# A change to a kernel

A Trainium2 kernel in raw Bass. Each change is traced through the code before it is run; then its result is given, and at the end why.

## The inputs

From the reference program:

~~~python
D_MODEL = 1024
BATCH = 1
SEQ = 512
DEPTH = 2
N_EVEN = (DEPTH + 1) // 2
N_ODD = DEPTH // 2
LRU_WIDTH = D_MODEL // 2
LRU_HEADS = 8
LRU_HEAD_DIM = LRU_WIDTH // LRU_HEADS
LRU_CONV = 4
LRU_C = 8.0
LRU_MIN_RAD = 0.9
LRU_MAX_RAD = 0.999
SC_WIDTH = D_MODEL // 2
SC_CONV = 3
EVEN_IN = 2 * LRU_WIDTH + 3 * SC_WIDTH
SGU_WIDTH = D_MODEL // 2
SGU_HEADS = 8
SGU_HEAD_DIM = SGU_WIDTH // SGU_HEADS
CHUNK = 128
FOX_HEADS = 8
FOX_HEAD_DIM = 64
FOX_WIDTH = FOX_HEADS * FOX_HEAD_DIM
Q_BLOCK = 128
ODD_IN = 2 * SGU_WIDTH + 3 * FOX_WIDTH + FOX_HEADS
D_FF = 2816
FFN_CONV = 3
EPS = 1e-6
CTX_LEN = 256
GRID_W = 64
BR_W = D_MODEL // 2
N_BRANCH = 3
DA_DH = 64
DA_DV = 2 * DA_DH
DA_HEADS = BR_W // DA_DV
ROPE_BASE = 10000.0
ML_DH = 128
ML_HEADS = BR_W // ML_DH
ML_CHUNK = 64
ML_CONV = 3
NA_DH = 64
NA_HEADS = BR_W // NA_DH
NA_KH_MAX = 8
NA_KW = 16
NA_QB = 16
NA_KBW = NA_QB + NA_KW
D_IN = sum(PROJ_SIZES)
_drawn_inputs = setup_inputs
def setup_inputs(seed=0):
    out = dict(first_inputs(seed))
    for name, value in second_inputs(seed + 1).items():
        if name != "x":
            out[name + "_2"] = value
    return out
def setup_inputs(seed=0):
    import zlib
    import numpy as np
    out = dict(_drawn_inputs(seed))
    spreads = {}
    factors = {'lru_ba': 7.393,
     'lru_bx': 4.655,
     'sgu_norm': 5.226,
     'fox_bf': 4.735,
     'b_mod_2': 3.788,
     'norm_g_2': 8.0,
     'da_lam_q_2': 7.643,
     'da_lam_k_2': 4.838,
     'da_norm_g_2': 8.0,
     'ml_conv_b_2': 54.005,
     'ml_norm_g_2': 8.0,
     'na_rpb_2': 8.0,
     'final_g_2': 7.92}
    for name, (base, spread) in spreads.items():
        noise = np.random.default_rng([zlib.crc32(name.encode()), seed]).standard_normal(out[name].shape)
        drawn = base * np.exp(spread * noise) if base else spread * noise
        out[name] = jnp.asarray(drawn.astype(out[name].dtype))
    for name, factor in factors.items():
        out[name] = (out[name] * factor).astype(out[name].dtype)
    return out
~~~

## The kernel

This version passes the check below. Parts that the changes do not touch are left out, as marked.

~~~python
from contextlib import ExitStack, contextmanager
import numpy as np
import concourse.bass as bass
from concourse import mybir
F32 = mybir.dt.float32
F32R = mybir.dt.float32r
ALU = mybir.AluOpType
ACT = mybir.ActivationFunctionType
AX = mybir.AxisListType.X
P = 128
D = 1024
KT = D // P
T = 512
TC = 256
TA = T + TC
SLAB = 256
# ... lines 17 to 40 left out
NWG = 48 * (KT - 1) + P
class Stage:
    def __init__(self, kind, base, prev, evs=(), at="H", ctx=False, layer=0, nt=4, mode="", src="", g="",
                 n=0, name="", jobs=(), passes=(), split=False, first=False, final=False, step0=0, apart=False,
                 era="hybrid", mods=0, keep=False, steps=(), early=0):
        self.kind, self.base, self.prev = kind, base, prev
        self.evs, self.at, self.ctx, self.layer, self.nt = evs, at, ctx, layer, nt
# ... lines 48 to 63 left out
        self.eng, self.sem, self.n, self.reg = eng, sem, 0, None
# ... lines 65 to 81 left out
def plan_stages():
    base, out, loads = {}, [], [Stage("", {}, None)]
    def add(kind, counts, **args):
        out.append(Stage(kind, dict(base), out[-1] if out else None, **args))
        counts = {**counts, "mod": args.get("mods", 0)}
        if "it" in counts:
            out[-1].after_apart = loads[-1].apart
            loads.append(out[-1])
        for k, v in counts.items():
            base[k] = base.get(k, 0) + v
# ... lines 92 to 95 left out
    def norm(mode, src, g, ctx=False, layer=0, **kw):
        bs = (6, 7) if ctx or mode == "both" else (6,)
        early = 8 if src == "load" else 6 if ctx or g == "final_g" else 7
        add("norm", {**full(*bs), **free(*bs), "sq": 8, "ss": early - 1, "rs": len(bs),
# ... lines 100 to 104 left out
    def units(evs, at, ctx=False, layer=0, **kw):
        n = len(evs)
        add("units", {"it": n, "w8": 2 * n, **full(0, 2, n=n), **free(0, 1, 2, 3, n=n),
                      **(full(1, 3, n=n) if ctx else {}), **(free(4, 5, n=n) if ctx else {}), **splits(n, kw)},
            evs=evs, ctx=ctx, layer=layer, at=at, **kw)
    def tok(evs, nt=4, **kw):
        n = len(evs)
        add("tok", {"it": n, "w8": 2 * n, **full(*range(nt - 1), n=n), **free(*range(nt), n=n), **splits(n, kw),
                    **(full(6, 7, n=4 * n) if evs == ["av"] else {}), **(free(6, 7, n=4 * n) if evs == ["av"] else {})},
# ... lines 114 to 120 stand in the diff
    norm("H", "res", "ffn_norm0", mods=2)
    for f in range(2):
        for part, n in enumerate(PARTS):
            add("up", {"it": n, "ws": n, "w8": 2 * n, **full(0, 2, n=n), **free(0, 1, 2, 3, n=n),
                       "cb": 4 * n, "sg": 2 * n, "hid": 2 * n, "hl": KT * (part == 0)}, layer=f, n=n, step0=sum(PARTS[:part]),
                split=True, apart=True, first=part == 0)
            add("down", {"it": 2, "ws": 2, "w8": 4, **full(0, 2, n=2), **free(0, 1, 2, 3, n=2)}, layer=f,
                n=2 * n, step0=sum(PARTS[:part]), split=True, apart=True, final=part == len(PARTS) - 1,
                mods=((2, 2, 1), (1, 0, 0))[f][part])
        if f == 0:
            norm("H", "down", "mix1_norm", mods=2)
            units(["u", "q", "k"], at="H", era="odd", split=True, first=True, mods=3)
            tok(["g", "v"], era="odd", split=True, final=True, mods=2)
            add("sgu", {**full(0, 1, 2, 3), **free(0, 1, 2, 3)})
            jobs = [dict(n=4 * t + qb, t=t, qb=qb, nk=P * (qb + 1), last=qb == 3) for t in range(4) for qb in range(4)]
            add("fox", {**full(0, 2, n=8), **free(0, 2, n=8), **full(4, n=16), **free(4, n=16), **full(7, n=4),
                        **free(7, n=4)}, jobs=jobs)
            assert base["mod"] == MODS_EVEN
            units(["res", "res"], at="Y", era="odd", split=True, first=True, final=True, mods=1)
            norm("H", "res", "ffn_norm1", mods=2)
    norm("both", "down", "final_norm")
    for l in range(LAYERS):
        ctx = l == 0
        if l:
            norm("mod", "res", "norm_g", ctx=True, layer=l)
        def merge(n):
            add("merge", {"it": 4, "ws": 4, "w8": 4, **full(0, 2, n=4), **free(0, 1, 2, 3, n=4),
                          **(full(1, 3, n=4) if ctx else {}), **(free(4, 5, n=4) if ctx else {}),
                          "gate": 12 if ctx else 8}, n=n, ctx=ctx, layer=l, split=True, apart=True, first=True, keep=True)
        if ctx:
            units(["ak", "aq", "az"], at="H", ctx=True, layer=l, split=True, first=True)
        else:
            units(["ak"], at="H", ctx=True, layer=l, split=True, first=True)
            units(["aq", "az"], at="H", layer=l, split=True)
        tok(["av"], nt=6, layer=l, split=True, final=True, keep=True)
        jobs, ng = [], 0
        for h in range(4):
            for qb in range(5 if ctx else 4):
                jobs.append(dict(n=len(jobs), h=h, qb=qb, ctx=qb == 4, g=ng, last=qb >= 3))
# ... lines 160 to 164 left out
        merge(0)
        if ctx:
            units(["bk", "bq", "bo", "bz"], at="H", ctx=True, layer=l, split=True)
# ... lines 168 to 210 left out
    for i, st in enumerate(out):
# ... lines 212 to 219 left out
def build(nc, x, ctx_in, w8, wb, wm, wf_in, wg_in, params, rows, lru_w, sgu_w, sgu_b, rope, rot, nbias, vlat, out):
# ... lines 221 to 225 left out
    def sem(name):
        if name not in sems:
            sems[name] = cx.enter_context(nc.semaphore(name))
        return sems[name]
    arena_base = -(-nc.sbuf_base // 32) * 32
    ARENA = sb("ARENA", [P, AREN])
# ... lines 232 to 235 left out
    pr_base = w_base + 4 * 2 * KT * SLAB
# ... lines 237 to 304 left out
    def over(name, base, at, shape):
        return nc.alloc_sbuf_tensor_at(name, shape, F32R, offset=base + 4 * at)
# ... lines 307 to 325 left out
    WFL = over("WFL", arena_base, oy_at + NWF, [P, NWF])
    assert odd_end + 2 * KT * SLAB <= AREN
    v_at = 20 * TA
    y_at_hyb = v_at + 6 * BW + 32
    hyb_at = y_at_hyb + 4 * TA
    WLX = over("WLX", w_base, 0, [P, 2, KT * SLAB])
    WHX = over("WHX", arena_base, hyb_at, [P, 2, KT * SLAB])
    HHX = over("HHX", arena_base, hyb_at + 2 * KT * SLAB, [P, KT, TA])
# ... lines 334 to 336 left out
    YTL = over("YTL", arena_base, hyb_at - 4 * TA, [P, 4, TA])
    YTH = over("YTH", arena_base, 8 * TA, [P, 4, TA])
    WLM = over("WLM", arena_base, 12 * TA, [P, 2, KT * SLAB])
    ACCL = over("ACCL", arena_base, 0, [P, KT, TA])
    ACCH = over("ACCH", arena_base, 12 * TA + 2 * KT * SLAB, [P, KT, TA])
# ... lines 342 to 362 left out
    cv = Carve(v_at)
    VE = cv(6, 4, P + 1)
    cv = Carve(v_at)
    LI, LX, LF, A0 = (cv(TA) for _ in range(4))
    A1 = LX
    WGR = A0
    cv = Carve(y_at_hyb)
    CV = cv(2, TA)
    B0, B1 = cv(TA), cv(TA)
    M0, M1 = RST[:, 0:TA], PR[:, 0:TA]
    MJ = RST[:, TA:TA + P]
# ... lines 374 to 381 stand in the diff
    assert cv.at <= hyb_at + 2 * KT * SLAB
    def pc(name, i=0):
# ... lines 384 to 387 left out
    in_layer0 = dict(
        da_probs=n_da, da_evac=n_da, da_o=n_da, da_max=n_da, da_half=16, da_scaled=8, da_turned=8, da_rs=8, da_y=8,
        ml_m=n_ml, ml_o=n_ml, ml_div=n_ml, ml_rs=8, ml_scaled=8, ml_turned=8, ml_y=8,
        decay=sum(len(ps["blocks"]) for ps in first["mlstm"].passes), ml_rows=1, ml_l=1, ml_ac=1, ml_emc=1,
        gate_mm=2, gate_f=2, gate_cols=2, wg_hi=1, wg_lo=1, wg_loaded=16, bqk=8, cv_scaled=8, rope_loaded=32,
        rope_done=8, na_probs=2 * n_na, na_max=n_na, na_values=n_na, v_stored=16 * 8, v_blocks=16 * 7)
    def past(name, layer):
        return in_layer0[name] if layer else 0
# ... lines 396 to 399 left out
    w_ready = [sem(f"w_ready{s}") for s in range(2)]
# ... lines 401 to 426 left out
    def wait_unit(eng, st, u, b, ctx):
        if b >= 4 or (not ctx and b % 2 == 1):
            eng.wait_ge(slab_used[b - 4 if b >= 4 else b // 2], st["it"] + u + 1)
# ... lines 430 to 434 left out
        if st.kind in ("up", "down"):
# ... lines 436 to 451 left out
    def pe_mod(pe, st, n, done=0):
# ... lines 453 to 474 left out
    def act_mod(act, st, n, done=0):
        for i in range(st["mod"] + done, st["mod"] + done + n):
            act.wait_ge(mod_used, i + 1)
            wait(act, sem("mod_summed"), i)
            act.activation(MODP[:, :], PS[:, 4 + i % 2, 0:SLAB], ACT.Copy).then_inc(sem("mod_out"), 1)
# ... lines 480 to 511 left out
    def pe_first_slab(pe, st, wh, wl, hi, lo):
        pe.wait_ge(wl_ready[0], st["ws"] + 1)
        for m in range(2):
            wait_free(pe, st, m, 0)
            for k in range(KT):
# ... lines 517 to 519 left out
                pe.matmul(PS[:, m, :], wh[:, 0, c], hi[:, k, 0:T], start=k == 0, stop=False)
                pe.matmul(PS[:, m, :], wl[:, 0, c], hi[:, k, 0:T], start=False, stop=False)
        for k in range(KT):
            pe.wait_ge(hl_ready, st["hl"] + k + 1)
            for m in range(2):
                c = slice(k * SLAB + m * P, k * SLAB + m * P + P)
                mm = pe.matmul(PS[:, m, :], wh[:, 0, c], lo[:, k, 0:T], start=False, stop=k == KT - 1)
                if k == KT - 1:
                    mm.then_inc(full[m] if m == 0 or st.ctx else slab_used[0], 1)
    def pe_units(pe, st):
        mod = 0
        if st.split:
            hi, lo, wh, wl = split_bufs(st)[:4]
            ready = (hl_ready, hl_all(st) - KT + 1)
            if st.at == "ACC":
                ready = (sem("acc_lo"), KT * st.layer + 1)
# ... lines 536 to 541 stand in the diff
                    pe_fox_gates(pe, st)
                if st.after_norm and u == 0:
                    pe_first_slab(pe, st, wh, wl, hi, lo)
# ... lines 545 to 554 stand in the diff
                if mod < st.mods:
                    pe_mod(pe, st, 1, mod)
                    mod += 1
    def pe_tok(pe, st):
        hi, lo, wh, wl, _ = split_bufs(st)
        for u in range(len(st.evs)):
            for s in range(2):
                pe.wait_ge(wl_ready[s], st["ws"] + u + 1)
                for t in range(st.nt):
# ... lines 564 to 566 left out
                    for k in range(4):
                        c = slice(k * BW, (k + 1) * BW)
                        xh, xl = hi[:, 4 * s + k, tt], lo[:, 4 * s + k, tt]
# ... lines 570 to 574 left out
                    elif s == 1:
                        mm.then_inc(full[t], 1)
                    if st.evs[u] == "av" and 6 * s + t < 8:
# ... lines 578 to 589 left out
    def pe_split_unit(pe, st, u, hi, lo, ready, kb=KT, slots=(0, 1)):
        for s in slots:
            pe.wait_ge(wl_ready[s], u + (st["ws"] + 1))
            for m in range(2):
                b = 2 * s + m
                wait_free(pe, st, b, u)
                for k in range(kb):
                    if s == slots[0] and m == 0:
                        pe.wait_ge(ready[0], ready[1] + k)
                    c = slice(k * SLAB + m * P, k * SLAB + m * P + P)
                    pe.matmul(PS[:, b, :], WH[:, s, c], hi(k), start=k == 0, stop=False)
                    pe.matmul(PS[:, b, :], WH[:, s, c], lo(k), start=False, stop=False)
                    mm = pe.matmul(PS[:, b, :], WL[:, s, c], hi(k), start=False, stop=k == kb - 1)
                mm.then_inc(slab_used[s] if m == 1 else full[b], 1)
    def pe_split_unit_x(pe, st, u, hi, lo, ready, kb=KT, slots=(0, 1), parts=((0, T), (T, TA))):
        _, _, wh, wl, _ = split_bufs(st)
        for s in slots:
            pe.wait_ge(wl_ready[s], u + (st["ws"] + 1))
            for t0, t1 in parts[:1 + st.ctx]:
                for m in range(2):
                    b = 2 * s + m if t0 == 0 else 4 + s
                    if t0 == 0 or m == 0:
                        wait_free(pe, st, b, u)
                    dst = PS[:, b, :] if t0 == 0 else PS[:, b, m * TC:(m + 1) * TC]
                    for k in range(kb):
                        if s == slots[0] and m == 0 and t0 == 0:
                            pe.wait_ge(ready[0], ready[1] + k)
                        c = slice(k * SLAB + m * P, k * SLAB + m * P + P)
                        pe.matmul(dst, wh[:, s, c], hi[:, k, t0:t1], start=k == 0, stop=False)
                        pe.matmul(dst, wh[:, s, c], lo[:, k, t0:t1], start=False, stop=False)
                        mm = pe.matmul(dst, wl[:, s, c], hi[:, k, t0:t1], start=False, stop=k == kb - 1)
                    last = m == 1 and (t0 == T or not st.ctx)
                    if t0 == 0:
                        mm.then_inc(slab_used[s] if last else full[b], 1)
                    elif last:
                        mm.then_inc(slab_used[s], 1)
    def pe_up(pe, st):
        def unit(i, slots=(0, 1)):
# ... lines 628 to 636 left out
    def pe_down(pe, st):
# ... lines 638 to 640 left out
        ready = st["hid"] - st.n + 1
# ... lines 642 to 644 left out
        for ks in (range(st.n - 2), range(st.n - 2, st.n)):
            for m in range(2):
                if ks[0] == 0:
                    wait_free(pe, st, m, 0)
                for k in ks:
                    if m == 0:
                        pe.wait_ge(hid_lo, ready + k)
# ... lines 652 to 658 left out
        pe_split_unit(pe, st, 0, tile_of(HIDH), tile_of(HIDL), (hid_lo, ready), kb=st.n, slots=(1,))
# ... lines 660 to 662 left out
        pe_split_unit(pe, st, 1, tile_of(HIDH), tile_of(HIDL), (hid_lo, ready), kb=st.n)
# ... lines 664 to 755 left out
    def pe_da(pe, st):
        ly, jobs = st.layer, st.jobs
        nj = len(jobs)
        def scores(j):
            n, h, p = j["n"], j["h"], 3 * (j["n"] % 2)
            wait_free(pe, st, p, n // 2)
            lo, hi = slice(0, 64), slice(64, 128)
# ... lines 763 to 779 left out
        def transposes(j):
# ... lines 781 to 784 left out
            wait(pe, sem("da_y"), past("da_y", ly) + outs)
# ... lines 786 to 830 left out
        ly = st.layer
# ... lines 832 to 896 left out
    def pe_merge(pe, st):
        with pe.Fori(0, 4) as i:
            pe_split_unit_x(pe, st, i, HHX, HL, (hl_ready, hl_all(st) - KT + 1), KT, (0,))
            pe_split_unit_x(pe, st, i, YTH, YTL, (sem("y_lo"), 4 * merge_no(st) + 1), 4, (1,))
    def merge_no(st):
        return 3 * st.layer + st.n
    def wait_y(pe, st):
        if st.n == 1:
            pe.wait_ge(sem("ml_y"), past("ml_y", st.layer) + (8 if st.ctx else 4))
        elif st.n == 0:
            pe.wait_ge(sem("da_y"), past("da_y", st.layer) + (8 if st.ctx else 4))
# ... lines 908 to 910 left out
    def pe_gates(pe, st):
        ly = st.layer
        pe.wait_ge(sem("wg_lo"), past("wg_lo", ly) + 1)
        for b, t0, t1 in ((6, 0, T), (7, T, TA)):
            wait_free(pe, st, b, 0)
            for k in range(KT):
                w = slice(48 * k, 48 * k + P)
                dst = PS[:, b, 0:t1 - t0]
                pe.matmul(dst, WGH[:, w], HHX[:, k, t0:t1], start=k == 0, stop=False)
                pe.matmul(dst, WGH[:, w], HL[:, k, t0:t1], start=False, stop=False)
                mm = pe.matmul(dst, WGL[:, w], HHX[:, k, t0:t1], start=False, stop=k == KT - 1)
            mm.then_inc(sem("gate_mm"), 1)
    def pe_gate_cols(pe, st):
        ly = st.layer
# ... lines 925 to 932 left out
        ly, passes = st.layer, st.passes
# ... lines 934 to 984 left out
    def act_norm(act, own, st):
# ... lines 986 to 1021 left out
        if nxt:
            hi = split_bufs(nxt)[0]
            for k in range(KT):
                act.wait_ge(h_ready, st["hr"] + k + 1)
                if st.mode in ("mod", "both"):
                    ins = act.activation(hi[:, k, 0:T], H[:, k, 0:T], ACT.Identity, bias=MODT[:, st.layer, k, 0:1])
                else:
                    ins = act.activation(hi[:, k, :], H[:, k, 0:T], ACT.Copy)
# ... lines 1030 to 1054 left out
    def act_ctxsum(act, own):
        act.wait_ge(sem("ctx_ms"), 1)
        act.preload_act_table_set("natural_log_exp_and_others")
# ... lines 1058 to 1064 stand in the diff
        own.link(act.activation(NSP[:, 0, :], lam, ACT.Abs))
        act.activation(NSP[:, 1, :], NSP[:, 0, :], ACT.Exp, scale=-1.0).then_inc(sem("lru_e"), 1)
        act.wait_ge(sem("lru_1e"), 1)
        act.activation(NSP[:, 3, :], NSP[:, 2, :], ACT.Ln).then_inc(sem("lru_ln"), 1)
    def act_units(act, own, st):
        if st.first and st.at != "Y":
            act_split_first(act, st)
        if st.norm_next:
            assert st.mods < len(st.evs)
        for u, ev in enumerate(st.evs):
            if ev == "u":
                act.wait_ge(sem("wf_loaded"), 16)
                act.activation(WFH[:, :], WFR, ACT.Copy).then_inc(sem("wf_hi"), 1)
                for r, v, c in ((slice(64, 128), FQ[64:128, 0:8:2, :], 64), (slice(0, 64), FQ[0:64, 1:8:2, :], 1)):
                    one = IDENT[r, c:c + 8:2].unsqueeze(2).broadcast_to([64, 4, T])
                    act.activation(v, one, ACT.Copy).then_inc(sem("fox_ones"), 1)
                for dst, src in ((FIDENT, IDENT), (FCAUS, MCAUS)):
                    act.activation(dst[:, :], src[:, :], ACT.Copy).then_inc(sem("fox_mask"), 1)
# ... lines 1083 to 1091 left out
            elif ev in ("ga", "u"):
# ... lines 1093 to 1098 left out
            elif ev in ("az", "cz", "bo"):
# ... lines 1100 to 1111 left out
            elif ev == "bz":
# ... lines 1113 to 1121 left out
            elif ev in ("bq", "bk"):
                dst, c0 = (Q, 0) if ev == "bq" else (K, 4)
                n0 = conv_no(st, u)
# ... lines 1125 to 1135 stand in the diff
                                         bias=pc("ml_conv", w + 3), scale=pc("ml_conv", w + 1))
                    if st.ctx:
                        c = 4 + m // 2
# ... lines 1139 to 1146 left out
                    elif st.ctx:
# ... lines 1148 to 1153 left out
            elif ev == "bp":
                for m in range(4):
                    act.wait_ge(freed[m], st["free", m] + u + 1)
                    act.activation(YH[:, 4 + m, :], Y[:, 4 + m, :], ACT.Copy).then_inc(sem("y8_hi"), 1)
                    if m % 2:
                        act_split(act, st, u + 1, m // 2)
            elif go_split(st, u):
# ... lines 1161 to 1163 left out
            if ev == "vb":
                act.wait_ge(sem("y_ready"), 4)
                for k in range(4):
                    act.activation(YH[:, k, :], Y[:, k, :], ACT.Copy).then_inc(sem("y8_hi"), 1)
# ... lines 1168 to 1171 left out
    def conv_no(st, u):
        if st.layer == 0:
            return 4 * u
        return 0 if st.evs[u] == "bk" else 4
    def act_tok(act, own, st):
        for u, ev in enumerate(st.evs):
# ... lines 1178 to 1187 left out
        if st.evs[0] == "g":
# ... lines 1189 to 1193 left out
    def wait_tok(eng, st, u, t):
        if t == st.nt - 1:
            eng.wait_ge(slab_used[1], st["it"] + u + 1)
        else:
            eng.wait_ge(full[t], st["full", t] + u + 1)
    def act_lru(act, own, st):
        for m in range(4):
            for g in range(2):
                b = (2 * m + g) % 4
# ... lines 1203 to 1208 stand in the diff
            act.activation(AG[:, m, :], RG[:, m, :], ACT.Exp, scale=NSP[:, 6, m:m + 1])
            act.activation(TH[:, m, :], RG[:, m, :], ACT.Tanh, scale=NSP[:, 7, m:m + 1]).then_inc(sem("lru_a"), 1)
# ... lines 1211 to 1213 left out
    def slab_size(st, s, last=False):
        return 4 * SLAB if st.kind == "merge" and s == 1 and not last else KT * SLAB
    def act_split(act, st, u, s, last=False):
        act.wait_ge(w_ready[s], (u + (st["it"] + 1)) * 16)
        wait(act, slab_used[s], u + st["it"])
        dst = split_bufs(st)[2]
        n = slab_size(st, s, last)
        act.activation(dst[:, s, 0:n], W[:, s, 0:n], ACT.Copy).then_inc(wh_ready[s], 1)
    def act_split_first(act, st):
        dst, _, _, _, n = split_bufs(st)
        if st.kind == "merge":
# ... lines 1225 to 1227 left out
        for k in range(KT if not (st.after_norm or st.keep) else 0):
            act.wait_ge(h_ready, st["hr"] - KT + k + 1)
            act.activation(dst[:, k, :], H[:, k, 0:n], ACT.Copy).then_inc(hh_ready, 1)
        if st.kind == "merge":
            n = TA if st.ctx else T
            for k in range(4):
                act.activation(YTH[:, k, 0:n], YT[:, k, 0:n], ACT.Copy).then_inc(sem("y_hi"), 1)
        act_split(act, st, 0, 1)
    def act_up(act, own, st):
# ... lines 1237 to 1240 left out
        with act.Fori(0, st.n) as i:
# ... lines 1242 to 1252 left out
            for m in range(2):
                act.wait_ge(hidden, i * 2 + (st["hid"] + m + 1))
                act.activation(HIDH[:, bass.ds(i * (2 * T) + m * T, T)],
                               ARENA[:, bass.ds(i * (2 * T) + (KT + m) * T, T)], ACT.Copy).then_inc(hid_hi, 1)
    def act_down(act, own, st):
# ... lines 1258 to 1272 left out
        own.link(act.activation(lz, lz, ACT.Exp, scale=-1.0))
        act.activation(lz, lz, ACT.Ln, bias=1.0).then_inc(sem("fox_l"), 1)
    SCALE = 0.125
    def act_fox(act, own, st):
# ... lines 1277 to 1286 left out
        def evac(j):
            n, nk = j["n"], j["nk"]
            act.wait_ge(full[4], st["full", 4] + n + 1)
            act.activation(FAT[:, n % 2, :].rearrange("p (a b) -> p a b", a=2)[:, :, 0:nk], PS[:, 4:6, 0:nk],
                           ACT.Copy).then_inc(freed[4], 1)
        def split(k):
            if k >= 4:
                act.wait_ge(freed[7], st["free", 7] + k - 3)
            act.activation(HHOY[:, k, :], OY[:, k, :], ACT.Copy).then_inc(hh_ready, 1)
# ... lines 1296 to 1311 left out
    def act_da(act, own, st):
        ly, jobs = st.layer, st.jobs
# ... lines 1314 to 1324 left out
        def evac(j):
# ... lines 1326 to 1328 left out
            act.activation(at[:, 0:T], PS[:, 6, :], ACT.Copy).then_inc(freed[6], 1)
            if not j["ctx"]:
                nl = sum(not i["ctx"] for i in jobs[:n])
                act.wait_ge(full[7], st["full", 7] + nl + 1)
                act.activation(at[:, T:TA], PS[:, 7, 0:TC], ACT.Copy).then_inc(freed[7], 1)
# ... lines 1334 to 1356 left out
    def act_na(act, own, st):
        ly, steps = st.layer, st.steps
# ... lines 1359 to 1368 left out
        def evac(e):
            if e["s"]:
                act.wait_ge(sem("na_values"), past("na_values", ly) + e["s"])
            for hh in range(2):
                act.wait_ge(full[4 + hh], st["full", 4 + hh] + e["s"] + 1)
                act.activation(NAT[:, hh, :], PS[:, 4 + hh, :], ACT.Copy).then_inc(freed[4 + hh], 1)
# ... lines 1375 to 1380 left out
    def act_merge(act, own, st):
# ... lines 1382 to 1389 left out
        def sums(ks):
            b, w = (5, TA) if st.ctx else (3, T)
            for k in ks:
                act.wait_ge(freed[b], st["free", b] + k // 2 + 1)
                act.activation(ACCH[:, k, 0:w], ACC[:, k, 0:w], ACT.Copy).then_inc(sem("acc_hi"), 1)
# ... lines 1395 to 1400 stand in the diff
        if st.n == 2:
            sums((6, 7))
        act_split(act, st, 4, 1, True)
    def act_gates(act, own, st):
# ... lines 1405 to 1411 stand in the diff
        own.link(act.activation(LF[0:8, :], LF[0:8, :], ACT.Exp, scale=-1.0))
        act.activation(LF[0:8, :], LF[0:8, :], ACT.Ln, bias=1.0).then_inc(sem("ml_l"), 1)
    def act_mlstm(act, own, st):
        ly, passes = st.layer, st.passes
# ... lines 1416 to 1464 left out
    def dve_norm(dve, own, st):
# ... lines 1466 to 1488 left out
        for k in range(KT):
            dst, g = X[:, k, :], pc(st.g, k)
            if st.mode == "mod":
                dst, g = H[:, k, 0:T], MG[:, k, 0:1]
            elif st.mode == "both":
                dst, g = H[:, k, 0:T], SMALL[:, 64 + k:65 + k]
            elif st.mode == "H":
# ... lines 1496 to 1498 left out
        for k in range(KT if nxt else 0):
            hi, lo = split_bufs(nxt)[:2]
            dve.wait_ge(hh_ready, nxt["hl"] + k + 1)
            if st.mode in ("mod", "both"):
                ins = dve.scalar_tensor_tensor(out=lo[:, k, 0:T], in0=H[:, k, 0:T], scalar=MODT[:, st.layer, k, 0:1],
                                               in1=hi[:, k, 0:T].bitcast(F32), op0=ALU.add, op1=ALU.subtract)
            else:
                ins = dve.tensor_tensor(lo[:, k, 0:T], H[:, k, 0:T], hi[:, k, :].bitcast(F32), ALU.subtract)
# ... lines 1507 to 1521 left out
    def dve_ctx(dve, ly):
# ... lines 1523 to 1525 left out
        for k in range(KT):
            dve.wait_ge(sem("ctx_hi"), KT * ly + k + 1)
            dve.scalar_tensor_tensor(out=HL[:, k, T:TA], in0=H[:, k, T:TA], scalar=MODT[:, ly, k, 1:2],
                                     in1=HHX[:, k, T:TA].bitcast(F32), op0=ALU.add,
                                     op1=ALU.subtract).then_inc(sem("ctx_lo"), 1)
    def dve_ctxsq(dve, own):
# ... lines 1532 to 1534 left out
        g0 = PCOL["final_norm"]
        own.link(dve.tensor_tensor(SMALL[:, 64:64 + KT], MG[:, :, 0], PC[:, g0:g0 + KT], ALU.mult))
        for k in range(1, KT):
# ... lines 1538 to 1544 stand in the diff
                          ALU.add).then_inc(sem("lam_sum"), 1)
        dve.wait_ge(sem("lam_exp"), 1)
        for l in range(LAYERS):
            init = 0.8 - 0.6 * float(np.exp(-0.3 * l))
            own.link(dve.tensor_tensor(LAM[:, l, 0:1], SMALL[:, 61 + 2 * l:62 + 2 * l],
                                       SMALL[:, 60 + 2 * l:61 + 2 * l], ALU.subtract))
            own.mark(dve.tensor_scalar(LAM[:, l, 1:2], LAM[:, l, 0:1], -init, None, ALU.add))
            own.mark(dve.tensor_scalar(DAG[:, l:l + 1], pc("da_g", l), 1.0 - init, None, ALU.mult))
        lam = PC[:, PCOL["lru_lambda"]:PCOL["lru_lambda"] + 4]
        tiny = 1e-30
        dve.wait_ge(sem("lru_e"), 1)
        dve.tensor_scalar(NSP[:, 2, :], NSP[:, 1, :], 1.0, None, ALU.add).then_inc(sem("lru_1e"), 1)
        dve.wait_ge(sem("lru_1e"), 1)
        own.link(dve.tensor_scalar(NSP[:, 4, :], NSP[:, 2, :], -1.0, tiny, ALU.add, ALU.add))
        own.link(dve.reciprocal(NSP[:, 4, :], NSP[:, 4, :]))
        dve.wait_ge(sem("lru_ln"), 1)
        own.link(dve.tensor_scalar(NSP[:, 5, :], NSP[:, 3, :], tiny, None, ALU.add))
        own.link(dve.tensor_tensor(NSP[:, 5, :], NSP[:, 5, :], NSP[:, 4, :], ALU.mult))
        own.link(dve.tensor_tensor(NSP[:, 5, :], NSP[:, 5, :], NSP[:, 1, :], ALU.mult))
        own.link(dve.tensor_scalar(NSP[:, 4, :], lam, -1.0, 0.0, ALU.mult, ALU.max))
        own.link(dve.tensor_tensor(NSP[:, 5, :], NSP[:, 5, :], NSP[:, 4, :], ALU.add))
        own.mark(dve.tensor_scalar(NSP[:, 6, :], NSP[:, 5, :], -8.0, None, ALU.mult))
        dve.tensor_scalar(NSP[:, 7, :], NSP[:, 5, :], 8.0, None, ALU.mult).then_inc(sem("lru_sp"), 1)
    def dve_y_low(dve, k):
        dve.wait_ge(sem("y8_hi"), k + 1)
        dve.tensor_tensor(YL[:, k, :], Y[:, k, :], YH[:, k, :].bitcast(F32), ALU.subtract).then_inc(sem("y8_lo"), 1)
    def dve_units(dve, own, st):
        if st.first and st.at != "Y":
            dve_split_first(dve, st)
        for u, ev in enumerate(st.evs):
# ... lines 1575 to 1586 left out
            elif ev == "cp":
# ... lines 1588 to 1592 left out
            elif ev == "u":
                dve.wait_ge(sem("wf_hi"), 1)
                dve.tensor_tensor(WFL[:, :], WFR, WFH[:, :].bitcast(F32), ALU.subtract).then_inc(sem("wf_lo"), 1)
# ... lines 1596 to 1666 left out
            elif ev in ("aq", "ak", "cq", "ck"):
# ... lines 1668 to 1683 left out
            elif ev == "bz":
# ... lines 1685 to 1700 left out
                        dve_split(dve, st, u + 1, s)
            elif ev in ("bq", "bk"):
# ... lines 1703 to 1715 stand in the diff
                    parts = [(0, T, PS[:, m, :])]
                    if st.ctx:
# ... lines 1718 to 1736 left out
    def dve_tok(dve, own, st):
        for u, ev in enumerate(st.evs):
# ... lines 1739 to 1754 left out
            else:
# ... lines 1756 to 1769 left out
                if ev == "bv":
                    own.wait()
# ... lines 1772 to 1777 stand in the diff
            dve.scalar_tensor_tensor(out=TH[:, m, :], in0=HS[:, m, :], scalar=1.0, in1=TH[:, m, :],
                                     op0=ALU.add, op1=ALU.mult).then_inc(sem("lru_t"), 1)
# ... lines 1780 to 1787 left out
    def dve_split(dve, st, u, s, last=False):
        dve.wait_ge(wh_ready[s], u + (st["ws"] + 1))
        _, _, hi, lo, _ = split_bufs(st)
        if last:
            lo = WLX
        n = slab_size(st, s, last)
        dve.tensor_tensor(lo[:, s, 0:n], W[:, s, 0:n], hi[:, s, 0:n].bitcast(F32),
                          ALU.subtract).then_inc(wl_ready[s], 1)
    def dve_split_first(dve, st):
        hi, lo, _, _, n = split_bufs(st)
        if not st.after_norm:
            dve_split(dve, st, 0, 0)
        for k in range(0 if st.after_norm or st.keep else KT):
            dve.wait_ge(hh_ready, st["hl"] + k + 1)
            dve.tensor_tensor(lo[:, k, 0:n], H[:, k, 0:n], hi[:, k, :].bitcast(F32),
                              ALU.subtract).then_inc(hl_ready, 1)
        if st.kind == "merge":
            n = TA if st.ctx else T
            for k in range(4):
                dve.wait_ge(sem("y_hi"), 4 * merge_no(st) + k + 1)
                dve.tensor_tensor(YTL[:, k, 0:n], YT[:, k, 0:n], YTH[:, k, 0:n].bitcast(F32),
                                  ALU.subtract).then_inc(sem("y_lo"), 1)
        dve_split(dve, st, 0, 1)
    def dve_up(dve, own, st):
# ... lines 1812 to 1820 left out
        with own.loop(st.n, 4) as i:
# ... lines 1822 to 1835 left out
            for m in range(2):
                at = bass.ds(i * (2 * T) + m * T, T)
                dve.wait_ge(hid_hi, i * 2 + (st["hid"] + m + 1))
                dve.tensor_tensor(HIDL[:, at], ARENA[:, bass.ds(i * (2 * T) + (KT + m) * T, T)],
                                  HIDH[:, at].bitcast(F32), ALU.subtract).then_inc(hid_lo, 1)
# ... lines 1841 to 1867 left out
    def dve_fox(dve, own, st):
# ... lines 1869 to 1891 left out
        def low(k):
            dve.wait_ge(hh_ready, st.split_next["hl"] + k + 1)
            dve.tensor_tensor(OYL[:, k, :], OY[:, k, :], HHOY[:, k, :].bitcast(F32),
                              ALU.subtract).then_inc(hl_ready, 1)
# ... lines 1896 to 1913 left out
    def dve_da(dve, own, st):
        ly, jobs = st.layer, st.jobs
# ... lines 1916 to 1957 left out
        def post(j):
            c0, c1 = (T, TA) if j["ctx"] else (0, T)
            dve.wait_ge(sem("da_turned"), past("da_turned", ly) + j["g"] + 1)
            dve.scalar_tensor_tensor(out=YT[:, j["h"], c0:c1], in0=PS[:, 6, 0:c1 - c0],
                                     scalar=DAG[:, ly:ly + 1], in1=Z[:, j["h"], c0:c1], op0=ALU.mult,
                                     op1=ALU.mult).then_inc(sem("da_y"), 1)
# ... lines 1964 to 1977 left out
        ly, steps = st.layer, st.steps
# ... lines 1979 to 2027 left out
    def dve_merge(dve, own, st):
# ... lines 2029 to 2046 left out
        def sums(ks):
            w = TA if st.ctx else T
            for k in ks:
                dve.wait_ge(sem("acc_hi"), KT * st.layer + k + 1)
                dve.tensor_tensor(ACCL[:, k, 0:w], ACC[:, k, 0:w], ACCH[:, k, 0:w].bitcast(F32),
                                  ALU.subtract).then_inc(sem("acc_lo"), 1)
        per = 0 if st.n == 0 else 2 + st.ctx
# ... lines 2054 to 2059 stand in the diff
        if st.n == 2:
            sums((6, 7))
        dve_split(dve, st, 4, 1, True)
    def dve_gates(dve, own, st):
        ly = st.layer
        bi, bf = (PC[0:8, PCOL[n] + ly:PCOL[n] + ly + 1] for n in ("gate_bi", "gate_bf"))
        for i, (b, t0, t1) in enumerate(((6, 0, T), (7, T, TA))):
            dve.wait_ge(sem("gate_f"), past("gate_f", ly) + i + 1)
            own.mark(dve.tensor_scalar(LI[0:8, t0:t1], PS[0:8, b, 0:t1 - t0], bi, None, ALU.add))
        zero = M0[0:8, :]
        own.mark(dve.memset(zero, 0.0))
        dve.wait_ge(sem("ml_l"), past("ml_l", ly) + 1)
        own.link(dve.tensor_scalar(LX[0:8, :], LX[0:8, :], bf, 0.0, ALU.add, ALU.min))
        own.link(dve.tensor_tensor(LF[0:8, :], LX[0:8, :], LF[0:8, :], ALU.subtract))
        seams = (((slice(T, TA), slice(0, T)), TA - 1),
                 ((slice(TA - 1, T - 1, -1), slice(T - 1, None, -1)), T))
        for b_, (parts, seam) in zip((B0, B1), seams):
            for i, p_ in enumerate(parts):
                init = 0.0 if i == 0 else b_[0:8, seam:seam + 1]
                own.link(dve.tensor_tensor_scan(b_[0:8, p_], LF[0:8, p_], zero[:, p_], init, ALU.add, ALU.add))
        for b_, a_ in ((B0, A0), (B1, A1)):
            own.mark(dve.tensor_tensor(a_[0:8, :], LI[0:8, :], b_[0:8, :], ALU.subtract))
        own.wait()
        for b_, a_, m_, (parts, seam) in zip((B0, B1), (A0, A1), (M0, M1), seams):
            for i, p_ in enumerate(parts):
                init = 0.0 if i == 0 else m_[0:8, seam:seam + 1]
                own.link(dve.tensor_tensor_scan(m_[0:8, p_], a_[0:8, p_], a_[0:8, p_], init, ALU.max, ALU.max))
        own.link(dve.tensor_tensor(B0[0:8, :], B0[0:8, :], M0[0:8, :], ALU.add))
        dve.tensor_tensor(B1[0:8, :], B1[0:8, :], M1[0:8, :], ALU.add).then_inc(sem("ml_rows"), 1)
    def dve_mlstm(dve, own, st):
        dve.wait_ge(sem("masks"), 3)
        ly, passes = st.layer, st.passes
# ... lines 2092 to 2161 left out
    def sp_slabs(sp, st, n, sources):
        peel = st["it"] == 0 or st.apart != st.after_apart
        def pair(i):
            for s, (src, size) in enumerate(sources(i)):
                if st.after_apart if isinstance(i, int) and i == 0 else st.apart:
                    sp.wait_ge(wl_ready[s], i + st["ws"])
                else:
                    wait(sp, slab_used[s], i + st["it"])
                sp.dma_start(W[:, s, 0:size], src.rearrange("a p n -> p (a n)")).then_inc(w_ready[s], 16)
        repeat(sp, n, peel, pair)
    def sp_stage(sp, st):
# ... lines 2173 to 2181 stand in the diff
            sp_slabs(sp, st, st.n, both8)
        elif st.kind == "down":
            for u in range(2):
                for s in range(2):
                    sp.wait_ge(wl_ready[s], u + st["ws"])
                    sp.dma_start(W[:, s, 0:st.n * SLAB],
                                 w8[st["w8"] + 2 * u + s, :, 0:st.n * SLAB]).then_inc(w_ready[s], 16)
        elif st.kind == "merge":
            sp_slabs(sp, st, 4, lambda i: [
                (w8[bass.ds(i + st["w8"], 1), :, :], S8),
                (wb[bass.ds(i + (12 * st.layer + 4 * st.n), 1), :, :], 4 * SLAB)])
        elif st.kind == "store":
            for k in range(2, KT + 1, 2):
                sp.wait_ge(x_normed, st["xn"] - KT + k)
                sp.dma_start(out[:, k - 2:k, :], X[:, k - 2:k, :]).then_inc(sem("stored"), 16)
            sp.wait_ge(sem("stored"), 16 * 4)
# ... lines 2198 to 2207 stand in the diff
    block = blocks.enter_context(nc.Block())
    @block.sync
    def _(sp):
        for half in range(2):
            sp.dma_start(X[:, 4 * half:4 * half + 4, :],
                         x[:, 4 * half:4 * half + 4, :]).then_inc(x_loaded[half], 16)
        sp.dma_start(PC[:, :], params).then_inc(loaded, 16)
        for st in stages:
            sp_stage(sp, st)
            if st.kind == "units" and st.evs[0] == "xa":
                sp.dma_start(PR[:, :], rows).then_inc(sem("rows_loaded"), 16)
    @block.gpsimd
    def _(pool):
# ... lines 2221 to 2241 left out
        pool.wait_ge(w_ready[1], 16)
        for i in range(2):
            pool.dma_start(mod_slab(i), wm[i, :, :, :]).then_inc(mod_loaded[i], 16)
        for st in stages:
            if st.kind == "units" and st.evs[0] == "u":
# ... lines 2247 to 2250 left out
                pool.wait_ge(sem("sgu_loaded"), 32)
                pool.affine_select(out=WT[:, :, :], in_=WT[:, :, :], compare_op=ALU.is_ge, fill=0.0, base=0,
# ... lines 2253 to 2258 stand in the diff
                for half in range(2):
                    pool.dma_start(XC[:, 4 * half:4 * half + 4, :],
                                   ctx_in[:, 4 * half:4 * half + 4, :]).then_inc(ctx_loaded, 16)
            if st.kind == "norm" and st.mode == "both":
# ... lines 2263 to 2269 left out
            if st.kind == "units" and st.evs[0] == "u":
# ... lines 2271 to 2275 left out
                        sem("fox_pad"), 1)
            if st.kind == "units" and st.evs[0] == "ak":
# ... lines 2278 to 2283 stand in the diff
                ly = st.layer
                for t in range(4):
# ... lines 2286 to 2295 left out
            if st.kind == "na":
                ly, steps = st.layer, st.steps
                for s in range(2):
                    pool.wait_ge(slab_used[s], st["it"])
# ... lines 2300 to 2305 left out
    def _(act):
        own = Own(act, sem("act_step"))
        for st in stages:
            if st.kind in SCALAR:
                SCALAR[st.kind](act, own, st)
    @block.vector
    def _(dve):
        own = Own(dve, sem("dve_step"))
        dve.memset(PS[:, 4:6, 0:SLAB], 0.0).then_inc(sem("mod_zero"), 1)
        for st in stages:
            if st.kind in VECTOR:
                VECTOR[st.kind](dve, own, st)
    @block.tensor
    def _(pe):
        pe.wait_ge(consts, 8)
        for st in stages:
            if st.kind == "lru":
# ... lines 2323 to 2327 left out
def _lay_out(a):
# ... lines 2329 to 2340 left out
    hyb.update(cq=h1, ck=h1 + 512, cv=h1 + 1024, cz=h1 + 1536)
# ... lines 2342 to 2344 left out
    for st in plan_stages():
        if st.kind in ("units", "tok"):
# ... lines 2347 to 2416 left out
    for v, (q0, k0) in enumerate(((0, 0), (16, 8), (48, 32))):
        for qb in range(2):
            for qc in range(8):
                c = q0 + 8 * qb + qc
                lo = min(max(c - 8, 0), 48)
# ... lines 2422 to 2457 left out
~~~

## The check

Each version is built for the chip and then run in the instruction-level simulator with its race detector on. The run must end, and the outputs must be finite and agree with the reference within bounds. A version can fail by a data race, a semaphore race, a deadlock, NaN or inf, wrong values, a read of memory that it has not written, or a refusal by the build. The simulator fills memory that was never written with NaN and refuses most reads of bytes that still belong to an earlier tile.

## Change 1, to the kernel above

~~~diff
--- before.py
+++ after.py
@@ -114,7 +114,6 @@
             evs=evs, nt=nt, **kw)
     norm("H", "load", "mix0_norm")
     units(["xa", "ga"], at="H", era="even", split=True, first=True, mods=2)
-    add("prep", {})
     add("lru", {**full(0, 1, 2, 3, n=2), **free(0, 1, 2, 3, n=2)})
     units(["cp", "vb", "bp"], at="H", era="even", split=True, mods=3)
     units(["res", "res"], at="Y", era="even", split=True, final=True, mods=1)
@@ -374,8 +373,8 @@
     AC = RST[:, TA + P:TA + P + 96].rearrange("p (a b) -> p a b", a=12)
     NAC = MCAUS[:, 0:96].rearrange("p (a b) -> p a b", a=12)
     EMC = PR[:, 2 * NWG:2 * NWG + 96].rearrange("p (a b) -> p a b", a=12)
-    WGH = over("WGH", pr_base, 0, [P, NWG])
-    WGL = over("WGL", pr_base, NWG, [P, NWG])
+    WGH = over("WGH", arena_base, v_at, [P, NWG])
+    WGL = over("WGL", arena_base, v_at + TA, [P, NWG])
     cv = Carve(scratch)
     DM, ZM = cv(2, T), cv(2, T)
     HB = cv(2, TA)
@@ -536,6 +535,8 @@
             elif st.at == "Y" and not st.first:
                 ready = (sem("y8_lo"), 1)
             for u, ev in enumerate(st.evs):
+                if ev == "bk":
+                    pe_gates(pe, st)
                 if ev == "bz":
                     pe_gate_cols(pe, st)
                 if ev == "q":
@@ -545,10 +546,6 @@
                     if st.ctx:
                         pe.wait_ge(sem("ctx_lo"), KT * (st.layer + 1))
                         pe_split_unit_x(pe, st, u, hi, lo, ready, slots=(0,), parts=((T, TA),))
-                    pe_split_unit_x(pe, st, u, hi, lo, ready, slots=(1,))
-                elif ev == "bk":
-                    pe_split_unit_x(pe, st, u, hi, lo, ready, slots=(0,))
-                    pe_gates(pe, st)
                     pe_split_unit_x(pe, st, u, hi, lo, ready, slots=(1,))
                 else:
                     pe_split_unit_x(pe, st, u, hi, lo, ready)
@@ -1058,7 +1055,7 @@
         own.link(act.activation(RST[:, T:TA], PS[:, 7, 0:TC], ACT.Ln, bias=EPSC[:, 0:1], scale=1.0 / D))
         act.activation(RST[:, T:TA], RST[:, T:TA], ACT.Exp, scale=-0.5).then_inc(sem("ctx_rs"), 1)
         act_ctx_hi(act, 0)
-    def act_prep(act, own, st):
+    def act_prep(act, own):
         act.wait_ge(sem("lam_sum"), 1)
         act.activation(SMALL[:, 60:64], SMALL[:, 56:60], ACT.Exp).then_inc(sem("lam_exp"), 1)
         lam = PC[:, PCOL["lru_lambda"]:PCOL["lru_lambda"] + 4]
@@ -1125,11 +1122,8 @@
                 for b in (2, 3, 5):
                     act.wait_ge(freed[b], st["free", b])
                 if ev == "bk":
-                    act.wait_ge(sem("wg_loaded"), past("wg_loaded", st.layer) + 16)
-                    act.activation(WGH[:, :], WGR[:, 0:NWG], ACT.Copy).then_inc(sem("wg_hi"), 1)
+                    act_gates(act, own, st)
                 for m in range(4):
-                    if ev == "bk" and m == 2:
-                        act_gates(act, own, st)
                     w = 4 * (8 * st.layer + c0 + m)
                     wait_unit(act, st, u, m, st.ctx)
                     ins = act.activation(CV[:, m % 2, 0:T], PS[:, m, :], ACT.Identity,
@@ -1203,6 +1197,7 @@
                 act.wait_ge(full[b], st["full", b] + m // 2 + 1)
                 act.activation((RG, IG)[g][:, m, :], PS[:, b, :], ACT.Sigmoid,
                                bias=pc(("lru_ba", "lru_bx")[g], m)).then_inc(freed[b], 1)
+        act_prep(act, own)
         act.wait_ge(sem("lru_sp"), 1)
         for m in range(4):
             act.wait_ge(freed[2 * m % 4], st["free", 2 * m % 4] + m // 2 + 1)
@@ -1395,6 +1390,9 @@
         with act.Fori(0, 3) as i:
             step(i)
             act_split(act, st, i + 1, 1)
+        if st.n == 0:
+            act.wait_ge(sem("wg_loaded"), past("wg_loaded", st.layer) + 16)
+            act.activation(WGH[:, :], WGR[:, 0:NWG], ACT.Copy).then_inc(sem("wg_hi"), 1)
         if st.n == 2:
             sums(range(6))
         step(3)
@@ -1405,7 +1403,7 @@
         ly = st.layer
         bf = PC[0:8, PCOL["gate_bf"] + ly:PCOL["gate_bf"] + ly + 1]
         for i, (b, t0, t1) in enumerate(((6, 0, T), (7, T, TA))):
-            act.wait_ge(sem("gate_mm"), past("gate_mm", ly) + i + 1)
+            act.wait_ge(sem("gate_mm"), past("gate_mm", ly) + 2)
             act.activation(LX[0:8, t0:t1], PS[32:40, b, 0:t1 - t0], ACT.Copy).then_inc(sem("gate_f"), 1)
         act.wait_ge(sem("gate_f"), past("gate_f", ly) + 2)
         own.link(act.activation(LF[0:8, :], LX[0:8, :], ACT.Abs, bias=bf))
@@ -1538,7 +1536,7 @@
             dve.wait_ge(sem("ctx_sq"), k + 1)
             wait(dve, sem("ctx_sq_summed"), k - 1)
             dve.tensor_tensor(H[:, 0, T:TA], H[:, 0, T:TA], H[:, k, T:TA], ALU.add).then_inc(sem("ctx_sq_summed"), 1)
-    def dve_prep(dve, own, st):
+    def dve_prep(dve, own):
         wait_loaded(dve)
         own.link(dve.tensor_tensor(RST[:, 0:256], PR[:, 0:256], PR[:, 256:512], ALU.mult))
         dve.tensor_reduce(SMALL[:, 56:60], RST[:, 0:256].rearrange("p (a b) -> p a b", b=64), AX,
@@ -1703,13 +1701,9 @@
                 c0 = 0 if ev == "bq" else 4
                 n0 = conv_no(st, u)
                 if ev == "bk":
-                    dve.wait_ge(sem("wg_hi"), past("wg_hi", st.layer) + 1)
-                    dve.tensor_tensor(WGL[:, :], WGR[:, 0:NWG], WGH[:, :].bitcast(F32),
-                                      ALU.subtract).then_inc(sem("wg_lo"), 1)
+                    dve_gates(dve, own, st)
                 done = sem(f"cv_done{st.layer}")
                 for m in range(4):
-                    if ev == "bk" and m == 2:
-                        dve_gates(dve, own, st)
                     w = 4 * (8 * st.layer + c0 + m)
                     dve.wait_ge(sem("cv_scaled"), past("cv_scaled", st.layer) + n0 + m + 1)
                     b = CV[:, m % 2, :]
@@ -1772,6 +1766,7 @@
                 if go_split(st, u):
                     dve_split(dve, st, u + 1, 1)
     def dve_lru(dve, own, st):
+        dve_prep(dve, own)
         for m in range(4):
             dve.wait_ge(sem("lru_a"), m + 1)
             own.link(dve.tensor_tensor(HS[:, m, :], AG[:, m, :], AG[:, m, :], ALU.mult))
@@ -2054,6 +2049,9 @@
         with own.loop(3, per) as i:
             step(i)
             dve_split(dve, st, i + 1, 1)
+        if st.n == 0:
+            dve.wait_ge(sem("wg_hi"), past("wg_hi", st.layer) + 1)
+            dve.tensor_tensor(WGL[:, :], WGR[:, 0:NWG], WGH[:, :].bitcast(F32), ALU.subtract).then_inc(sem("wg_lo"), 1)
         if st.n == 2:
             sums(range(6))
         step(3)
@@ -2173,9 +2171,6 @@
         S8 = KT * SLAB
         def both8(i):
             return [(w8[bass.ds(i * 2 + (st["w8"] + s), 1), :, :], S8) for s in range(2)]
-        if st.kind == "units" and st.evs[0] == "bk":
-            sp.wait_ge(sem("da_y"), past("da_y", st.layer) + (8 if st.layer == 0 else 4))
-            sp.dma_start(WGR[:, 0:NWG], wg_in[st.layer, :, :]).then_inc(sem("wg_loaded"), 16)
         if st.kind in ("units", "tok"):
             sp_slabs(sp, st, len(st.evs), both8)
         elif st.kind == "up":
@@ -2198,10 +2193,10 @@
     PE = dict(norm=pe_norm, units=pe_units, tok=pe_tok, lru=pe_lru, up=pe_up, down=pe_down,
               sgu=pe_sgu, fox=pe_fox, merge=pe_merge, da=pe_da, na=pe_na,
               mlstm=pe_mlstm)
-    SCALAR = dict(prep=act_prep, norm=act_norm, units=act_units, tok=act_tok, lru=act_lru, up=act_up, down=act_down,
+    SCALAR = dict(norm=act_norm, units=act_units, tok=act_tok, lru=act_lru, up=act_up, down=act_down,
                   fox=act_fox, merge=act_merge, da=act_da, na=act_na,
                   mlstm=act_mlstm)
-    VECTOR = dict(prep=dve_prep, norm=dve_norm, units=dve_units, tok=dve_tok, lru=dve_lru, up=dve_up,
+    VECTOR = dict(norm=dve_norm, units=dve_units, tok=dve_tok, lru=dve_lru, up=dve_up,
                   down=dve_down, sgu=dve_sgu, fox=dve_fox, da=dve_da, na=dve_na,
                   merge=dve_merge, mlstm=dve_mlstm)
     blocks = ExitStack()
@@ -2253,6 +2248,8 @@
                                    pattern=[[0, 8], [1, P]], channel_multiplier=-1).then_inc(sem("wt_masked"), 1)
             for i in range(st["mod"] + 2, min(st["mod"] + st.mods + 2, MODS)):
                 pool.wait_ge(mod_used, i - 1)
+                if st.kind in ("units", "tok"):
+                    pool.wait_ge(w_ready[1], 16 * (st["it"] + i - 1 - st["mod"]))
                 pool.dma_start(mod_slab(i), wm[i, :, :, :]).then_inc(mod_loaded[i % 2], 16)
             if st.mods and st["mod"] + st.mods == MODS:
                 pool.wait_ge(mod_used, MODS - 1)
@@ -2278,6 +2275,9 @@
                 pool.wait_ge(h_ready, st["hr"])
                 for dst, src in ((RC, rope[0, :, :]), (RS_, rope[1, :, :])):
                     pool.dma_start(dst[:, :], src).then_inc(sem("rope_loaded"), 16)
+            if st.kind == "merge" and st.n == 0:
+                pool.wait_ge(sem("da_y"), past("da_y", st.layer) + (8 if st.layer == 0 else 4))
+                pool.dma_start(WGR[:, 0:NWG], wg_in[st.layer, :, :]).then_inc(sem("wg_loaded"), 16)
             def bias(ly, i):
                 pool.dma_start(NB[i % 2], nbias[ly, i, :, :]).then_inc(sem(f"nb_{ly}_{i % 2}"), 16)
             if st.kind == "tok" and st.evs[0] == "cv":
~~~

### Trace

1. The hunks in order.
- Plan: the `prep` stage goes; it carried no counts.
- `WGH`, `WGL`: moved from `pr_base` 0 and NWG to `arena_base` `v_at` and `v_at + TA`.
- `pe_units`: `pe_gates` runs before the `bk` unit, not between its slots; banks 6, 7; `gate_mm`.
- `act_prep`, `dve_prep`: the stage argument is dropped, and each is called inside lru (ACT after the sigmoids, DVE first).
- ACT `bk`: the `WGH` copy leaves and `act_gates` comes first. DVE `bk`: the `WGL` subtract leaves and `dve_gates` comes first.
- `act_merge`, `dve_merge`, n == 0: the copy and subtract arrive after the three-trip loop; `wg_loaded`, `wg_hi`, `wg_lo`.
- `act_gates`: both trips wait for `gate_mm` +2.
- SP: the `WGR` load leaves; Pool issues it at merge 0 after the same `da_y`.
- Tables lose `prep`; Pool's mod loads gain a wait on `w_ready[1]`.

2. Prep removal. The counts hold `{}` plus `mod` 0, so no base moves and `assert base["mod"] == MODS_EVEN` is unaffected. The loop at line 210 that sets the neighbour flags is left out. Both table entries go with the stage, and both functions are called with their new arity `(engine, own)`.

3. Does prep inside lru deadlock? DVE starts with `dve_prep`, increments `lam_sum`, then waits `lam_exp` >= 1. ACT first runs 8 sigmoids: m=0 uses banks 0, 1; m=1 banks 2, 3; m=3 banks 2, 3 again. They wait `full[b]`, and each increments `freed[b]`. The printed part of this loop needs nothing from DVE's lru work. Then `act_prep` waits `lam_sum`, gives `lam_exp` and `lru_e`; DVE gives `lru_1e`; ACT gives `lru_ln`; DVE gives `lru_sp`, on which ACT waits next. Each wait has its increment earlier on the other queue. DVE's loop waits `lru_a`, which ACT gives later. No cycle.

4. Could sigmoid outputs overwrite what prep reads? `dve_prep` reads `PR[:, 0:512]` and writes `RST[:, 0:256]`; the placement of `RG` and `IG` is left out. The printed views only show use of about 1024 columns each in RST and PR, against 2048 for an `RG` of four T tiles. No printed line makes them overlap. `wait_loaded(dve)` moves along with the read.

5. Sizes. NWG = 48*7 + 128 = 464 and TA = 768. `WGH` is v_at+0..464, inside `LI`; `WGL` is v_at+768..1232, inside `LX`; `WGR = A0` is v_at+2304..2768. The three are disjoint. The last window in `pe_gates` is 48*7..464, so every column read was written.

6. Who else owns those bytes at merge 0? `VE` starts at v_at with 6*4*129 = 3096 columns, so it covers all three. Pool waits `da_y` at 8 in layer 0, and past 8 + 4 in layer 1. The last `da_y` comes from `post` after the transposes of the last output, which need all earlier attention sums, so PE's attention reads of these bytes are over. ACT writes `WGH` only after `wg_loaded`, DVE writes `WGL` only after `wg_hi`: both inherit that order.

7. Does merge itself use the range? v_at = 15360. `YTH` is 6144..9216; `WLM` is 9216..13312; `ACCH` is 13312..19456, which does cover v_at. `ACCH` is written only in `sums`, called under `if st.n == 2`. At merge 0 of layer 0 it is not yet used, and at layer 1 the earlier use is a layer behind, before the norm and the whole `da`. `YTL` starts at v_at + 3104 and `HHX`, `WHX` lie later. Merge's temporaries at the left-out lines are not visible.

8. Does the chain in merge block? Pool's DMA needs only `da_y`, already produced by DVE before it enters merge. ACT finishes trips 0..2, waits `wg_loaded`, copies, then step 3. DVE finishes trips 0..2, waits `wg_hi`, subtracts, then step 3. ACT's copy precedes any wait on DVE's step 3, and trips 0..2 do not need it. Pool's own queue at this point holds older stages; the new wait in step 13 must be tested for that.

9. PE: `pe.wait_ge(sem("wg_lo"), past + 1)` now precedes the `bk` unit. `wg_lo` comes from DVE in merge 0, which does not wait for the `bk` unit. Banks 6 and 7 are guarded by `wait_free` and by the same `wg_lo`, whose increment follows DVE's last reads of them, and merge uses 0 to 5. The reads of `HHX` and `HL` formerly stood behind the unit's `ready` wait. Now they lean on older PE waits: `hl_ready` in `pe_merge` for 0:T, and `ctx_lo` at `KT * (st.layer + 1)` in the first ctx unit for T:TA. Both precede on PE's queue, so they close it in both layers.

10. Overlap after the matmuls: `act_gates` writes `LX[0:8]` over `WGL`. With the old wait, trip 0 would start at the first `gate_mm` while bank 7's matmuls still read `WGL`; the new line waits +2 on both trips, and matmuls complete in program order. DVE writes `LI` over `WGH` after `gate_f` +1, itself after both `gate_mm`. `A0` overwrites `WGR` after ACT's read (`wg_hi`) and DVE's own read (`wg_lo` through PE and `gate_f`). `A1 = LX` is written after ACT's Abs has read it, by `ml_l`.

11. `B0`, `B1` sit at y_at_hyb + 2*TA..4*TA, on top of `YTL`. `dve_gates` now runs before any conv tile, so does PE still read `YTL`? Its writes follow `gate_f`, which follows `gate_mm`; PE issued the merge matmuls earlier and completes them in order. `CV` writes still wait on `wait_unit`. `M1` lies on PR, where `WGH` used to be; fewer users remain there now.

12. Bank order: ACT reads bank 6, gives `gate_f` 1, then reads bank 7 while DVE reads 6; DVE takes 7 after `gate_f` 2. No two engines meet in one bank. Gates before m=0: `act_gates` needs `gate_mm` only, `dve_gates` needs `gate_f` and `ml_l`; PE has gated first and then runs the unit, so `cv_scaled` follows. Results must now survive conv m=0, 1 as well: these use the same two `CV` slots as m=2, 3 did.

13. The mod wait: `16 * (it + i - 1 - mod)`. For `xa, ga` (it 0, mod 0, mods 2): i=2 needs 16, i=3 needs 32; two units load 32. For `cp, vb, bp` mods 3: i = mod+2..mod+4 needs it+1..it+3, three units. `u, q, k` is alike; `g, v` needs it+2; `res` it+1. Never above it + n. Does a cycle arise? PE's mod after unit u uses slab mod+u; for u=2 that is i=mod+2, which needs unit 0's slab only. That was loaded long before. Slab DMA u+1 waits `slab_used` or `wl_ready` of slab u, so only one transfer per slot counts at a time, and a multiple of 16 means that transfer landed.

14. Operands: Pool's DMA moves the same bytes the SP DMA moved, through SWDGE, into SBUF; ACT copy and DVE subtract work SBUF to SBUF. `wg_loaded` reaches 16 and then 32, the second load far after the first was consumed.

15. Weighing: no printed line leads to a failure. The riskiest new access is ACT's write of `LX` over `WGL`, closed by `act.wait_ge(sem("gate_mm"), past("gate_mm", ly) + 2)`. Left over are unseen merge temporaries and the placement of `RG`. The forecast is that the version will pass.

Verdict before the run: it passes the check (chance of passing: 82 in 100).

### Result

The version passed the check.

## Why change 1 passed

A near version failed with a data race:

~~~text
RaceCondition: Single-core race (core 0)
WRITE(ARENA) without proper synchronization with prior op READ(WGL_76) which is PE instruction #6735, but this WRITE is only synchronized with PE instructions through #6732.
Prior Instruction I-15286 :  PE Matmult out=[dt.float32@PS_set+3584:[[4096, 128], [1, 256]]] in=[dt.float32r@HHX_69_set+512:[[6144, 128], [1, 256]], dt.float32r@WGL_76_set:[[464, 128], [1, 128]]] start_tensor_calc=False stop_tensor_calc=False tile_size=(128, 128) tile_position=(0, 0) 
[cut]
~~~

From that version to this one:

~~~diff
--- before.py
+++ after.py
@@ -1404,5 +1404,5 @@
         bf = PC[0:8, PCOL["gate_bf"] + ly:PCOL["gate_bf"] + ly + 1]
         for i, (b, t0, t1) in enumerate(((6, 0, T), (7, T, TA))):
-            act.wait_ge(sem("gate_mm"), past("gate_mm", ly) + i + 1)
+            act.wait_ge(sem("gate_mm"), past("gate_mm", ly) + 2)
             act.activation(LX[0:8, t0:t1], PS[32:40, b, 0:t1 - t0], ACT.Copy).then_inc(sem("gate_f"), 1)
         act.wait_ge(sem("gate_f"), past("gate_f", ly) + 2)
~~~

The move of `WGL` to `v_at + TA` is where this could most easily have broken. `LI, LX, LF, A0 = (cv(TA) for _ in range(4))` puts `LX` at the same start, so the gate low weights (464 columns) lie inside the 768 columns of `LX`, whose first 8 partitions `act_gates` overwrites.

`pe_gates` increments `gate_mm` twice: once after the last matmul into bank 6, and once after the last into bank 7. Both groups read `WGL`. The first `LX` copy drains bank 6, so `i + 1` protects that bank but not the weights.

The near version's message shows this: the prior read is a PE matmul of `WGL_76` from column 0 into `PS_set+3584`, which is 7 × 512, bank 7 with 256 columns. The ARENA write is ordered only through #6732, before #6735. The message is cut, so the writer is likely the first `LX` copy. The differing line waits for `past("gate_mm", ly) + 2` on both trips, and the Trainium skill's TensorE page says matmuls complete in program order.

DVE's writes of `LI` over `WGH` follow `gate_f`, hence the same wait. In the kernel before the change `WGL` stood NWG columns past `pr_base`, so the printed layout kept `LX` off it and `i + 1` was enough. The deciding rule, a wait past the last read, comes from the code and the message.

The trace in hindsight. The forecast was right. Step 10 decided it: it named the overlap of `LX` with `WGL`, the bank 7 matmuls and the `+ 2` wait, the same hazard the near version's message reports. The recounts hold: 464 weight columns, 3096 for `VE`, 15360 for `v_at`, and 16 and 32 for the first mod waits. Step 4 rested on the unseen placement of `RG` and `IG`, step 7 on unseen merge temporaries, and step 2 on an unseen flag loop. The pass settles these doubts for the simulator only; a run on a chip is not run.

To carry over. When a weight buffer is moved onto bytes that a later stage uses as scratch, check that the first scratch write waits for the last matmul reading the weights, and not only for the matmul group whose bank it drains.
